# A change to a kernel

A Trainium2 kernel in raw Bass. Each change is traced through the code before it is run; then its result is given, and at the end why.

## The inputs

From the reference program:

~~~python
D_MODEL = 1024
BATCH = 1
SEQ = 512
DEPTH = 2
GRID_W = 64
MIX_WIDTH = 2 * D_MODEL
FOURIER_WIDTH = MIX_WIDTH // 2
N_FOURIER_GROUPS = 4
FOURIER_GROUP = FOURIER_WIDTH // N_FOURIER_GROUPS
ATTN_WIDTH = MIX_WIDTH - FOURIER_WIDTH
HEAD_DIM = 128
N_Q_HEADS = ATTN_WIDTH // HEAD_DIM
N_KV_HEADS = 2
Q_PER_KV = N_Q_HEADS // N_KV_HEADS
KV_WIDTH = N_KV_HEADS * HEAD_DIM
Q_BLOCK = 128
ROPE_THETA = 10000.0
ROPE_AXIS_DIM = HEAD_DIM // 2
RNN_WIDTH = MIX_WIDTH
N_RNN_BLOCKS = 16
RNN_BLOCK = RNN_WIDTH // N_RNN_BLOCKS
CONV_WIDTH = 4
CONV_LEFT = 2
RG_LRU_C = 8.0
NORM_EPS = 1e-6
EVEN_IN_WIDTH = 2 * FOURIER_WIDTH + ATTN_WIDTH + 2 * KV_WIDTH + ATTN_WIDTH
EVEN_SPLITS = (FOURIER_WIDTH,
               2 * FOURIER_WIDTH,
               2 * FOURIER_WIDTH + ATTN_WIDTH,
               2 * FOURIER_WIDTH + ATTN_WIDTH + KV_WIDTH,
               2 * FOURIER_WIDTH + ATTN_WIDTH + 2 * KV_WIDTH)
DEPTH_2 = 1
CHUNK = 64
EPS = 1e-6
GDN_HEADS = 8
GDN_DK = 128
def setup_inputs(seed=0):
    out = dict(first_inputs(seed))
    for name, value in second_inputs(seed + 1).items():
        if name != "x":
            out[name + "_2"] = value
    return out
def setup_inputs(seed=0):
    import zlib
    import numpy as np
    out = dict(_drawn_inputs(seed))
    spreads = {}
    factors = {'q_gain': 8.0,
     'k_gain': 4.675,
     'gate_a_b': 8.0,
     'gate_x_b': 5.785,
     'gdn_out_norm_w_2': 3.96,
     'hgrn_out_norm_w_2': 2.722,
     'norm_xattn_w_2': 5.196,
     'norm_mem_w_2': 5.15,
     'router_group_b_2': 64.0,
     'router_expert_b_2': 30.743,
     'final_norm_w_2': 7.628,
     'norm_ffn_w_2': 8.0}
    for name, (base, spread) in spreads.items():
        noise = np.random.default_rng([zlib.crc32(name.encode()), seed]).standard_normal(out[name].shape)
        drawn = base * np.exp(spread * noise) if base else spread * noise
        out[name] = jnp.asarray(drawn.astype(out[name].dtype))
    for name, factor in factors.items():
        out[name] = (out[name] * factor).astype(out[name].dtype)
    return out
~~~

## The kernel

This version passes the check below. Parts that the changes do not touch are left out, as marked.

~~~python
from contextlib import ExitStack
import numpy as np
import concourse.bass as bass
from concourse import mybir
F32 = mybir.dt.float32
F32R = mybir.dt.float32r
I32 = mybir.dt.int32
U32 = mybir.dt.uint32
ACT = mybir.ActivationFunctionType
ALU = mybir.AluOpType
AX = mybir.AxisListType
P = 128
SEQ = 512
NT = SEQ // P
D = 1024
# ... lines 16 to 24 left out
HEADS = 8
# ... lines 26 to 34 left out
NE = NG * EPG
# ... lines 36 to 38 left out
OVER = 2 * SEQ // BLK - 1
BLOCKS = NE + OVER
RAW = 4
# ... lines 42 to 48 left out
    half = GROUP // 2
    out["c_dft_c"] = (np.concatenate([np.cos(ang)[:, :half + 1], np.sin(ang)[:, 1:half]], 1) / np.sqrt(GROUP)).astype(np.float32)
    s = np.arange(SEQ)
    half = SEQ // 2
# ... lines 53 to 63 left out
    col = (s % grid_w).astype(np.float32)[:, None] * inv[None, :]
# ... lines 65 to 87 left out
def build(nc, io):
    ctx = ExitStack()
    sems = {}
    REUSED = {
# ... lines 92 to 135 left out
        "s_ope": ("y_done", KD),
        "s_ds": ("fw_done", KD),
        "l2_ss": ("par_T", 4),
        "g_cum": ("gate_done", 4 * RB),
        "router_in": ("h_saved", 16),
# ... lines 141 to 146 stand in the diff
        "e_in11": ("qkT_done", 3 * NT),
        "e_in12": ("qkT_act", 2 * NT),
        "e_in14": ("g_M32", 2 * HEADS),
        "e_in15": ("g_M64", 2 * HEADS),
        "e_in20": ("x_in1", 32),
# ... lines 152 to 165 left out
        "last_sum": ("rp_hi", RB // 4 + NT - 1),
        "last_added": ("rp_lo", RB // 4 + NT - 1),
# ... lines 168 to 178 left out
    def after(name, n):
        return sem(name), (REUSED[name][1] + n if name in REUSED else n)
    def sem(name):
        if name in REUSED:
            name = REUSED[name][0]
        if name not in sems:
            sems[name] = ctx.enter_context(nc.semaphore(name))
        return sems[name]
# ... lines 187 to 203 left out
        return nc.alloc_sbuf_tensor_at(name, shape, dtype, offset=regions + region * REG + at)
    masks = place("masks", [P, 11, P])
    ident, m_le, m_gt, m_addT, m_addS = (masks[:, k] for k in range(5))
# ... lines 207 to 217 left out
    rows_of = place("rows_of", [P, 2, BLOCKS + 1])
    rows_next = place("rows_next", [P, 2, OVER])
    row_now = place("row_now", [P, 2])
    assert cursor[0] <= 229344, cursor[0]
    psum = [ctx.enter_context(nc.psum_tensor(f"bank{b}", [P, 512], F32)) for b in range(8)]
# ... lines 223 to 230 left out
    units, panels = [], []
# ... lines 232 to 254 left out
    def two_panels(firsts, lasts, evac):
# ... lines 256 to 260 left out
        ids = []
# ... lines 262 to 290 left out
    TALL = pn["xr"][0]
# ... lines 292 to 307 left out
    resid = view("resid", 0, [P, NT, D])
    hT_hi, hT_lo = view("hT_hi", 1, [P, KD, SEQ], F32R), view("hT_lo", 2, [P, KD, SEQ], F32R)
    xs = view("xs", 3, [P, NT, D])
# ... lines 311 to 391 left out
    gdn_par = nc.alloc_sbuf_tensor_at("gdn_par", [P, 2, HEADS], F32, offset=rope_at + 3072)
# ... lines 393 to 408 left out
    before = scratch("before", [P, NT + 1, NE])
# ... lines 410 to 420 left out
    tok_of = scratch("tok_of", [BLK, BLOCKS + 1], I32)
    over = scratch("over", [P, OVER + 1], I32)
    hot_r = view("hot_r", 5, [P, 2 * NT, BLK], at=8192)
    hot_b = view("hot_b", 5, [P, 2 * NT, BLOCKS + 1], at=4096)
    hot_t = view("hot_t", 5, [P, 2 * NT, BLOCKS + 1], at=6144)
    SETS, PIECES = 3, 6
    pieces = [[raw[(len(units) + k) % RAW] for k in range(4)] + [view(f"piece0{4 + k}", 2, [P, 4, 512], at=8192 * k) for k in range(2)],
              [nc.alloc_sbuf_tensor_at(f"piece1{k}", [P, 4, 512], F32, offset=split_at + 8192 * k) for k in range(4)]
              + [view(f"piece1{4 + k}", 1, [P, 4, 512], at=8192 * k) for k in range(2)],
              [view(f"piece2{k}", (3, 4, 7)[k // 2], [P, 4, 512], at=8192 * (k % 2)) for k in range(6)]]
    xg = view("xg", 5, [BLK, D])
    xT = [view(f"xT{b}", 5, [P, KD, BLK], at=4096 + 2048 * b) for b in range(2)]
    gu_rows = view("gu_rows", 5, [P, FF // P, P], at=8192)
    silu_g, act_h = view("silu_g", 5, [P, FF // P, BLK], at=10240), view("act_h", 5, [P, FF // P, BLK], at=11264)
    ey_hi = [view(f"ey_hi{b}", 5, [P, 512], F32R, at=12288 + 2048 * b) for b in range(2)]
# ... lines 436 to 447 stand in the diff
    def col(c, n=1):
        return small[:, c:c + n]
    def pcol(c, n=1):
        return par[:, c:c + n]
    def f32(ap):
        return ap.bitcast(F32)
# ... lines 454 to 461 left out
        def link(self, ins):
            self(ins)
            self.wait()
# ... lines 465 to 472 left out
    for k in range(RAW):
        slot = (len(units) + k) % RAW
        REUSED[f"e_in0{k}"] = (f"raw_in{slot}", 16 * len(range(slot, len(units), RAW)))
    unit_free = {u["split"]: u["free"] for u in units}
    apart = {panels[pn["qkv2"][0]]["units"][0]: (view("w_hi_apart", 4, [P, 4, 512], F32R), view("w_lo_apart", 4, [P, 4, 512], F32R, at=8192))}
# ... lines 478 to 481 left out
    def row_parts(k):
        return [slice(0, SEQ)] if k else [slice(t * P, t * P + P) for t in range(NT)]
# ... lines 484 to 491 left out
    def at_row(name, t):
        if name == "final":
            return rows_at["final"] + 2 * t + 1
        if name == "mix":
            return rows_at["final"] + 2 * t + 2
        return rows_at[name] + t + 1
# ... lines 498 to 509 left out
    def _(sp):
        x_rows = io["x"][0].rearrange("(t p) d -> p t d", p=P)
        def x_tiles(ts):
            for t in ts:
                sp.dma_start(resid[:, t], x_rows[:, t]).then_inc(sem(f"x_in{t}"), 16)
        sp.dma_start(ident, io["c_masks"][0]).then_inc(sem("first_in"), 16)
        sp.dma_start(prow[G_EVEN:G_EVEN + KD, 0], io["even_norm"][0].rearrange("(r p) -> r p", p=P)).then_inc(sem("first_in"), 16)
        x_tiles((0, 1))
        for u in units:
# ... lines 519 to 521 left out
            if n >= RAW:
                sp.wait_ge(sem("lo_done"), units[n - RAW]["split"] + 1)
            dst = raw[s][:]
            if u["src"].shape[1] == KD:
                dst = dst.rearrange("p k (h n) -> p (k h) n", h=2)
            sp.dma_start(dst, u["src"]).then_inc(sem(f"raw_in{s}"), 16)
# ... lines 528 to 533 left out
        def fetch(e, ks):
            for k in ks:
                sp.dma_start(pieces[e % SETS][k][:], expert(e, k)).then_inc(after(f"e_in{e % SETS}{k}", 0)[0], 16)
        together(sp, 20)
        fetch(0, (4, 5))
        fetch(1, (4, 5))
        for k in range(RAW):
            sp.wait_ge(sem("lo_done"), units[len(units) - RAW + k]["split"] + 1)
            fetch(0, (k,))
        together(sp, 21)
        fetch(2, (5,))
        for m in (len(split_of) - 2, len(split_of) - 1):
            name, n = unit_free[m]
            sp.wait_ge(sem(name), n)
            fetch(1, range(2 * (m % SPL), 2 * (m % SPL) + 2))
        sp.wait_ge(*after("rt_pe", 1))
        fetch(2, (2, 3))
        sp.wait_ge(*after("rt_exp", 1))
        fetch(2, (4,))
        sp.wait_ge(sem("hn_saved"), 16 * 2)
        sp.wait_ge(*after("hnT_pe", KD))
        fetch(2, (0, 1))
        for e in range(SETS, NE):
            old = e - SETS
            sp.wait_ge(sem("gu_used"), 2 * old + 1)
            fetch(e, (0, 2))
            sp.wait_ge(sem("gu_used"), 2 * old + 2)
            fetch(e, (1, 3))
            sp.wait_ge(sem("d_used"), 2 * old + 1)
            fetch(e, (4,))
            sp.wait_ge(sem("d_used"), 2 * old + 2)
            fetch(e, (5,))
        n_over = sp.value_load(over[0:1, OVER:OVER + 1], min_val=0, max_val=OVER)
        with sp.If(n_over > 0):
            with sp.Fori(NE, BLOCKS) as b:
                e = sp.value_load(over[0:1, bass.ds(b - NE, 1)], min_val=0, max_val=NE - 1)
                sp.wait_ge(sem("d_used"), 2 * b)
# ... lines 571 to 580 stand in the diff
    def _(pool):
        def load(dst, src, name):
            pool.dma_start(dst, src).then_inc(sem(name), 16)
        def rows(r, k, src):
            n = src.shape[0]
            load(prow[r:r + n, k], src, "par_in")
        def vec(a):
            return a.rearrange("(r p) -> r p", p=P)
        rows(G_ODD, 0, vec(io["odd_norm"][0]))
        rows(G_MIX, 0, vec(io["norm_mix_w_2"][0]))
        rows(G_X, 0, vec(io["norm_xattn_w_2"][0]))
        rows(G_MEM, 0, vec(io["norm_mem_w_2"][0]))
        rows(CONV_B, 0, vec(io["conv_b"][0]))
        rows(LB, 0, io["hgrn_lb_2"].rearrange("l (r p) -> (l r) p", p=P))
        rows(LAM, 0, io["rglru_lambda"][0].rearrange("l (r p) -> (l r) p", p=P))
        rows(0, 1, io["conv_w"][0].rearrange("l (r p) -> (l r) p", p=P))
        rows(64, 1, io["gate_a_b"][0].rearrange("l r p -> (l r) p"))
        rows(96, 1, io["gate_x_b"][0].rearrange("l r p -> (l r) p"))
        rows(0, 2, io["conv_w_2"][0].rearrange("l (r p) -> (l r) p", p=P))
# ... lines 600 to 617 left out
        pool.wait_ge(sem("norm_rows"), at_row("odd", NT - 1))
        load(r_dram.rearrange("(t p) d -> p t d", p=P), resid[:], "resid_out")
        def gate_weights(blk):
            for g, w in enumerate(("gate_a_w", "gate_x_w")):
# ... lines 622 to 640 left out
        for f in range(2 * HEADS):
            if f % 2 == 0:
                pool.wait_ge(sem("silu2"), f // 2 + 1)
# ... lines 644 to 646 left out
        def part(e, dst, level):
# ... lines 648 to 650 left out
        for n in range(0, 2 * HEADS, 4):
            for e in range(4):
# ... lines 653 to 655 left out
                part(e, nm16[e][:, 1], 0).then_inc(sem("g_M16"), 1)
# ... lines 657 to 668 left out
            for e in range(4):
                part(e, below[e][:, 0], 1).then_inc(sem("g_M32"), 1)
            for e in range(4):
                part(e, below[e][:, 1], 2).then_inc(sem("g_M64"), 1)
# ... lines 673 to 690 left out
        last = panels[pn["br_b"][-1]]
# ... lines 692 to 699 left out
        pool.wait_ge(sem("norm_rows"), at_row("ffn", NT - 1))
# ... lines 701 to 720 left out
    def _(pe):
# ... lines 722 to 726 left out
        def gemm_unit(p, ui, act_in, feature, ntok=SEQ, js=None):
# ... lines 728 to 735 left out
            for j in js:
                for k in range(4):
                    kk = 4 * ui + k
                    ah, al = act_in(kk)
                    first, last = kk == 0, last_unit and k == 3
# ... lines 741 to 762 left out
        def turn(name, t, fs):
            pe.wait_ge(sem("norm_rows"), at_row(name, t))
# ... lines 765 to 790 left out
        pe.transpose(psum[0][:, 0:KD], prow[0:KD, 0], ident[0:KD, 0:KD]).then_inc(sem("par_T"), 1)
# ... lines 792 to 818 left out
        for k, n in enumerate((104, 128, 96)):
            pe.transpose(psum[5 + k][:, 0:n], prow[0:n, k], ident[0:n, 0:n]).then_inc(sem("par_T"), 1)
# ... lines 821 to 1081 left out
        last = panels[pn["qkv2"][-2]]
# ... lines 1083 to 1085 left out
        last = panels[pn["qkv2"][-1]]
# ... lines 1087 to 1091 left out
        for n in range(0, 2 * HEADS, 4):
# ... lines 1093 to 1113 left out
            if n == 0:
                pe.wait_ge(sem("silu2"), 3 * HEADS // 2 - 1)
                pe.wait_ge(*after("l2_mul", 2 * HEADS))
            if n == 12:
                pe.wait_ge(sem("silu2"), 3 * HEADS // 2)
# ... lines 1119 to 1209 left out
        last = panels[pn["i"][-1]]
        pe.wait_ge(sem("evac_act"), last["at"] + last["nj"])
        for h in range(HEADS):
# ... lines 1213 to 1215 left out
            tr.then_inc(sem("h_kdT"), 1)
# ... lines 1217 to 1279 left out
        last = panels[pn["mix_out"][0]]
        pe.wait_ge(sem("evac_dve"), last["at"] + last["nj"])
        for t in range(MEM // P):
            pe.wait_ge(sem("norm_rows"), at_row("mem", t))
# ... lines 1284 to 1293 left out
        for half in range(2):
# ... lines 1295 to 1326 left out
        last = panels[pn["xq"][0]]
# ... lines 1328 to 1354 left out
        first = 4 * (pn["xo"][0] % 2)
        def turn_ffn(t, fs):
            pe.wait_ge(sem("norm_rows"), at_row("ffn", t))
# ... lines 1358 to 1361 left out
        for half, p in enumerate(pn["xo"]):
# ... lines 1363 to 1368 left out
        for k in range(KD):
            pe.wait_ge(*after(("hnT_act", "hnT_dve")[k % 2], k // 2 + 1))
            for t in range(NT):
                mm = pe.matmul(psum[first][:, t * R:t * R + R], hnT[:, k, t * P:t * P + P], w_router[:, k], start=k + t == 0, stop=k + t == KD + NT - 2)
# ... lines 1373 to 1377 left out
        for n in range(2 * NT):
            for half in HALVES:
                mm = pe.matmul(psum[3][half, 0:BLOCKS + 1], hot_r[:, n], hot_t[:, n], start=n == 0, stop=n == 2 * NT - 1)
        mm.then_inc(sem("rt_pe"), 1)
        pe.wait_ge(*after("rt_taken", 3))
        for n in range(2 * NT):
            for half in HALVES:
                mm = pe.matmul(psum[5][half, 0:BLOCKS + 1], hot_r[:, n], hot_b[:, n], start=n == 0, stop=n == 2 * NT - 1)
        mm.then_inc(sem("rt_pe"), 1)
        def rows_T():
            for f in range(KD):
                rows = xg[:, 512 * (f // 4) + f % 4:512 * (f // 4) + 512:4]
                tr = pe.transpose(psum[X_BANK][:, f * BLK:f * BLK + BLK], rows, ident[0:BLK, 0:BLK])
            tr.then_inc(sem("x_T"), 1)
        def gate_up(w, x, arrived):
            for f in range(KD):
# ... lines 1394 to 1396 left out
                for half, rows in enumerate(HALVES):
                    mm = pe.matmul(psum[GU_BANK][rows], x[:, f], w[2 * half + f // 4][:, f % 4], start=f == 0, stop=f == KD - 1)
                if f % 4 == 3:
                    mm.then_inc(sem("gu_used"), 1)
        def acts_T():
            for k in range(FF // P):
                tr = pe.transpose(psum[H_BANK][:, k * P:k * P + P], gu_rows[:, k], ident)
            tr.then_inc(sem("h_T"), 1)
        def down(w, arrived):
            for k in range(FF // P):
                if k % 2 == 0:
                    arrived(4 + k // 2)
                for half, rows in enumerate(HALVES):
# ... lines 1410 to 1434 stand in the diff
                pe.wait_ge(sem("x_rows"), 16 * (e + 2))
# ... lines 1436 to 1442 stand in the diff
            down(pieces[e % SETS], lambda k: pe.wait_ge(*piece_in(e, k)))
        n_over = pe.value_load(over[0:1, OVER:OVER + 1], min_val=0, max_val=OVER)
        with pe.If(n_over > 0):
            with pe.Fori(NE, BLOCKS) as b:
                pe.wait_ge(sem("x_out"), b)
                pe.wait_ge(sem("x_rows"), 16 * b + 16)
                pe.matmul(psum[X_BANK][:, 0:BLK], xg[:, 0:512:4], ident[0:BLK, 0:BLK], start=True, stop=True)
                rows_T()
                pe.wait_ge(sem("x_out"), b + 1)
                gate_up(pieces[2], xT[0], lambda k: pe.wait_ge(after(f"e_in2{k}", 0)[0], 16 * b + (after(f"e_in2{k}", 16 * (NE // SETS + 1))[1] - 16 * NE)))
                pe.wait_ge(sem("gu_out"), b + 1)
                pe.matmul(psum[H_BANK][:, 0:P], gu_rows[:, 0], ident, start=True, stop=True)
                acts_T()
                pe.wait_ge(sem("e_prod"), b + 1)
# ... lines 1457 to 1470 stand in the diff
        next_hi = [0]
        def stage(wait=True):
            stage_n[0] += 1
            act.activation(mark_a[0:1, 0:1], mark_a[0:1, 1:2], ACT.Copy).then_inc(sem("act_stage"), 1)
            if wait:
                together(act, stage_n[0])
        def hi_to(m_end):
            while next_hi[0] < min(m_end, len(split_of)):
# ... lines 1479 to 1483 left out
                act.activation(split_to(m)[0][:], raw[n % RAW][:], ACT.Copy).then_inc(sem("hi_done"), 1)
                next_hi[0] += 1
        def gemm(ps, evac, ahead=SPL):
            for x, p in enumerate(ps):
                m0 = panels[p]["units"][0]
# ... lines 1489 to 1491 left out
                hi_to(m0 + len(panels[p]["units"]))
# ... lines 1493 to 1496 left out
            hi_to(panels[ps[-1]]["units"][-1] + 1 + ahead)
# ... lines 1498 to 1503 left out
        def to(dst, func=ACT.Copy, **kw):
            return lambda x, j, bank: act.activation(dst(x, j), bank[:], func, **kw)
        def square(name, src, t):
            act.activation((mem_xs if name == "mem" else normed[name])[:, t], src[:, t], ACT.Square,
                           accum_out=col(SS + t)).then_inc(sem("norm_ss"), 1)
        def root(name, t):
            act.wait_ge(sem("norm_var"), at_row(name, t))
            act.activation(col(RS + t), col(SS + t), ACT.Sqrt).then_inc(sem("norm_std"), 1)
        def norm_rows(name, src, tiles=range(NT), added=None):
            for t in tiles:
                if added:
                    act.wait_ge(sem("evac_dve"), panels[added]["evac_at"][t])
                square(name, src, t)
                root(name, t)
        def norm_T(name, g, hi, nt=NT):
            for f in range(KD):
                act.wait_ge(sem("norm_T"), feat_at[name] + (f | 1 if name == "mem" else f) + 1)
                bank = norm_bank(name, f)
                act.activation(hi[:, f], bank, ACT.Copy, scale=pcol(g + f)).then_inc(sem("norm_hi"), 1)
# ... lines 1523 to 1537 left out
        for g in (0, 1, 3):
            act.wait_ge(sem("z_done"), g + 1)
            for dst, src in z_parts(g):
                act.activation(dst, src, ACT.Copy).then_inc(sem("z_act"), 1)
# ... lines 1542 to 1546 left out
        act.activation(col(T1, 32), col(T0, 32), ACT.Exp, scale=-1.0).then_inc(sem("lam_exp"), 1)
# ... lines 1548 to 1583 left out
        for i in range(n_i):
# ... lines 1585 to 1587 left out
            act.activation(probs[i % 4][:], psum[4 + i % 4][:], ACT.Exp, bias=col(T0 + i % 32), scale=HD ** -0.5,
                           accum_out=col(SUMS + i)).then_inc(sem("at_exp"), 1)
# ... lines 1590 to 1628 left out
        def tanhs(b):
            if b < 2:
                act.wait_ge(sem("resid_out"), 16)
            for it, c in its_of(b):
                act.wait_ge(sem("gate_sig"), 2 * it + 1)
                act.activation(rt[:, it % 8], rr[:, it % 8], ACT.Tanh, scale=col(HALF + c)).then_inc(sem("rg_tanh"), 1)
        def exps(b):
            for it, c in its_of(b):
                act.wait_ge(sem("rg_tanh"), it + 1)
                act.activation(rr[:, it % 8], rr[:, it % 8], ACT.Exp, scale=col(DECAY + c)).then_inc(sem("rg_a"), 1)
# ... lines 1639 to 1647 left out
        first = panels[TALL]["units"][0]
# ... lines 1649 to 1694 left out
        for t in range(NT):
            act.wait_ge(sem("evac_dve"), panels[pn["odd_out"][-1]]["evac_at"][t])
            act.activation(squared[2 * t % 3][:], resid[:, t], ACT.Square, accum_out=col(SS + t)).then_inc(sem("norm_ss"), 1)
            act.wait_ge(sem("norm_rows"), at_row("final", t))
            act.activation(squared[(2 * t + 1) % 3][:], normed["mix"][:, t], ACT.Square, accum_out=col(T1 + t)).then_inc(sem("norm_ss"), 1)
            act.wait_ge(sem("norm_var"), at_row("mix", t))
            act.activation(col(T2 + t), col(T1 + t), ACT.Sqrt).then_inc(sem("norm_std"), 1)
            act.activation(col(RS + t), col(SS + t), ACT.Sqrt).then_inc(sem("norm_std"), 1)
        norm_T("mix", G_MIX, hT_hi)
        def conv2_base(n):
# ... lines 1705 to 1707 left out
            for j in range(2):
                f = 2 * n + j
                act.wait_ge(sem("panel_done"), tall_end(p, j))
                act.activation(qkvT[:, f], tall_bank(p, j)[:], ACT.Copy, scale=pcol(CONV2 + 72 + f)).then_inc(sem("conv2_base"), 1)
        def silu2(n):
# ... lines 1713 to 1715 left out
            act.activation(pair, pair, ACT.Silu).then_inc(sem("silu2"), 1)
# ... lines 1717 to 1740 left out
        def decays(n, es, slot, name):
            for e in es:
                act.wait_ge(*after(name, n + e + 1))
                for c in range(2):
                    k = (2 * (e % 2) + c) * HEADS + (n + e) // 2
                    ins = act.activation(gs[e][slot][:, c], gs[e][slot][:, c], ACT.Exp, bias=col((GG if slot == 1 else CUM) + k),
                                         scale=1.0 if slot == 1 else -1.0)
# ... lines 1748 to 1750 left out
        for n in range(3 * HEADS // 2):
# ... lines 1752 to 1768 left out
            if n == 3:
# ... lines 1770 to 1776 left out
                act.activation(col(T1, 32), col(T1, 32), ACT.Exp, scale=-1.0).then_inc(sem("g_act"), 1)
# ... lines 1778 to 1844 left out
        def branch(b, w_panels):
# ... lines 1846 to 1848 left out
            dst = merged if b == "a" else gate_b
# ... lines 1850 to 1867 left out
        def exps(hs):
            for h in hs:
                act.wait_ge(*after("h_q", h + 1))
                act.activation(hexp[:, h], hcum[:, h], ACT.Exp, scale=-1.0).then_inc(sem("h_en"), 1)
# ... lines 1872 to 1890 left out
        for h in H8:
            act.wait_ge(sem("h_kdT"), h + 1)
# ... lines 1893 to 1908 left out
        last = panels[pn["mix_out"][-1]]
# ... lines 1910 to 1930 left out
        for i in range(n_x):
# ... lines 1932 to 1934 left out
            act.activation(xprobs[i % 4][:], psum[4 + i % 4][:, 0:MEM], ACT.Exp, bias=col(T0 + i), scale=XD ** -0.5,
                           accum_out=col(SUMS + i)).then_inc(sem("xa_exp"), 1)
# ... lines 1937 to 1951 left out
        norm_rows("ffn", resid, added=pn["xo"][-1])
# ... lines 1953 to 1968 left out
        for e in range(NE):
# ... lines 1970 to 1977 left out
            act.activation(ey_hi[e % 2][:], psum[Y_BANK][:], ACT.Copy, scale=rows_of[:, 1, e:e + 1]).then_inc(sem("ey_hi"), 1)
        n_over = act.value_load(over[0:1, OVER:OVER + 1], min_val=0, max_val=OVER)
        with act.If(n_over > 0):
            with act.Fori(NE, BLOCKS) as b:
                act.wait_ge(sem("gu_used"), 2 * b)
                act.wait_ge(sem("x_T"), b + 1)
                x_out(xT[0])
                act.wait_ge(sem("gu_used"), 2 * b + 2)
                gu_out()
# ... lines 1987 to 1997 stand in the diff
        stage_n = [0]
        next_lo = [0]
        def stage(wait=True):
            stage_n[0] += 1
            dve.memset(mark_d[0:1, 0:1], 0.0).then_inc(sem("dve_stage"), 1)
            if wait:
                together(dve, stage_n[0])
        def lo_to(m_end):
            while next_lo[0] < min(m_end, len(split_of)):
                m = next_lo[0]
                dve.wait_ge(sem("hi_done"), m + 1)
                dve.tensor_tensor(split_to(m)[1][:], raw[split_of[m] % RAW][:], f32(split_to(m)[0][:]),
                                  ALU.subtract).then_inc(sem("lo_done"), 1)
                next_lo[0] += 1
        def gemm(ps, evac, ahead=SPL, before_last=None, read_last=True):
            for x, p in enumerate(ps):
                m0 = panels[p]["units"][0]
# ... lines 2015 to 2017 left out
                lo_to(m0 + len(panels[p]["units"]))
# ... lines 2019 to 2024 left out
            lo_to(panels[ps[-1]]["units"][-1] + 1 + ahead)
# ... lines 2026 to 2031 left out
        def add_to(dst):
            def evac(x, j, bank):
                d = dst[:, j, x * 512:x * 512 + 512]
                return dve.tensor_tensor(d, bank[:], d, ALU.add)
            return evac
        def variance(name, t):
            dve.wait_ge(sem("norm_ss"), at_row(name, t))
            dve.tensor_scalar(col(SS + t), col(SS + t), 1.0 / D, EPS, ALU.mult, ALU.add).then_inc(sem("norm_var"), 1)
        def scale(name, src, t, rows=None, gain=None):
            out = rows if rows is not None else (mem_xs if name == "mem" else normed[name])
            dve.wait_ge(sem("norm_std"), at_row(name, t))
            own.link(dve.reciprocal(col(RS + t), col(RS + t)))
            if gain is None:
                ins = dve.tensor_scalar(out[:, t], src[:, t], col(RS + t), None, ALU.mult)
            else:
                ins = dve.scalar_tensor_tensor(out[:, t], src[:, t], col(RS + t), gain[:], ALU.mult, ALU.mult)
            ins.then_inc(sem("norm_rows"), 1)
        def norm_rows(name, src, tiles=range(NT), add=None, **kw):
            for x, t in enumerate(tiles):
                if add:
                    add(t)
                if x:
                    scale(name, src, tiles[x - 1], **kw)
                variance(name, t)
            scale(name, src, tiles[-1], **kw)
        def norm_T(name, g, hi, lo, nt=NT):
            for f in range(KD):
                dve.wait_ge(sem("norm_hi"), feat_at[name] + (f | 1 if name == "mem" else f) + 1)
                bank = norm_bank(name, f)
                dve.scalar_tensor_tensor(lo[:, f], bank, pcol(g + f), f32(hi[:, f]), ALU.mult, ALU.subtract).then_inc(sem("norm_lo"), 1)
# ... lines 2062 to 2107 left out
        for dst, src in z_parts(2):
            dve.tensor_copy(dst, src).then_inc(sem("z_dve"), 1)
# ... lines 2110 to 2121 left out
        dve.tensor_tensor(col(T2, 8), pcol(LB, 8), pcol(LB + 8, 8), ALU.subtract).then_inc(sem("lb_diff"), 1)
# ... lines 2123 to 2139 left out
        last = panels[pn["qkv"][-1]]
# ... lines 2141 to 2147 left out
        for t in range(NT):
            if t in (1, 2):
                lo_to(next_lo[0] + 1)
            for buf, h0, n, gi in parts:
# ... lines 2152 to 2161 left out
                last = dve.tensor_tensor(x, rot1[:, 0:n], rot2[:, 0:n], ALU.add)
# ... lines 2163 to 2180 left out
        def head_lo(h):
            dve.wait_ge(sem("at_hi"), h + 1)
            dve.tensor_tensor(mixa_lo[:, h], agate[:, h], f32(mixa_hi[:, h]), ALU.subtract).then_inc(sem("at_lo"), 1)
# ... lines 2184 to 2209 left out
        def conv(i):
            for j in range(2):
# ... lines 2212 to 2219 left out
                tap(3, slice(0, SEQ - 1), slice(1, SEQ)).then_inc(sem("evac_dve"), 1)
# ... lines 2221 to 2239 left out
        def rnn_lo(k):
            for j, ts in enumerate(row_parts(k)):
                dve.wait_ge(sem("rp_hi"), k + NT if k else j + 1)
                dve.tensor_tensor(rp_lo[:, 4 * k:4 * k + 4, ts], rgate[:, 4 * k:4 * k + 4, ts], f32(rp_hi[:, 4 * k:4 * k + 4, ts]),
                                  ALU.subtract).then_inc(sem("rp_lo"), 1)
        first = panels[TALL]["units"][0]
# ... lines 2246 to 2289 left out
        def with_gain(t):
            dve.wait_ge(sem("evac_dve"), panels[pn["odd_out"][1]]["evac_at"][t])
            dve.tensor_tensor(xs_mix[:, t], resid[:, t], final_gain[:], ALU.mult).then_inc(sem("norm_rows"), 1)
        def first_variance(t):
            dve.wait_ge(sem("norm_ss"), at_row("final", t))
            own(dve.tensor_scalar(col(T3 + t), col(SS + t), EPS / D, EPS * EPS, ALU.mult, ALU.add))
            dve.tensor_scalar(col(SS + t), col(SS + t), 1.0 / D, EPS, ALU.mult, ALU.add).then_inc(sem("norm_var"), 1)
        def both_variances(t):
            dve.wait_ge(sem("norm_ss"), at_row("mix", t))
            own.wait()
            dve.scalar_tensor_tensor(col(T1 + t), col(T1 + t), 1.0 / D, col(T3 + t), ALU.mult, ALU.add).then_inc(sem("norm_var"), 1)
        def scale_mix(t):
            dve.wait_ge(sem("norm_std"), rows_at["final"] + 2 * t + 1)
            own.link(dve.reciprocal(col(T2 + t), col(T2 + t)))
            dve.tensor_scalar(xs_mix[:, t], xs_mix[:, t], col(T2 + t), None, ALU.mult).then_inc(sem("norm_rows"), 1)
        def scale_final(t):
            dve.wait_ge(sem("norm_std"), rows_at["final"] + 2 * t + 2)
            own.link(dve.reciprocal(col(RS + t), col(RS + t)))
            dve.scalar_tensor_tensor(resid[:, t], resid[:, t], col(RS + t), final_gain[:], ALU.mult, ALU.mult).then_inc(sem("h_rows"), 1)
# ... lines 2309 to 2371 left out
        def l2_inverse(a):
            dve.wait_ge(*after("l2_std", a + 1))
            dve.reciprocal(l2_rows[a][:], l2_rows[a][:]).then_inc(sem("l2_inv"), 1)
        def l2_scale(a, hs):
            dve.wait_ge(*after("l2_back", 16 * a + 16))
            dve.wait_ge(sem("silu2"), (a + 1) * HEADS // 2)
# ... lines 2378 to 2420 left out
        for n in range(3 * HEADS // 2):
# ... lines 2422 to 2431 left out
            if n == 1:
                dve.wait_ge(sem("ab_hi"), 1)
                dve.tensor_tensor(wab_lo[:], w_ab[:], f32(wab_hi[:]), ALU.subtract).then_inc(sem("ab_lo"), 1)
# ... lines 2435 to 2496 left out
        for t in range(NT):
            s_in, s_out = gstate[t % 2], gstate[(t + 1) % 2]
            for hg in range(2):
                hs = slice(4 * hg, 4 * hg + 4)
                if t:
                    dve.wait_ge(*after("s_ws", 2 * (t - 1) + hg + 1))
                    dve.wait_ge(*after("s_ds", 2 * (t - 1) + hg + 1))
                    dve.tensor_tensor(vnew[:, hs], u_tok[:, t, hs], psum[hg][:].rearrange("p (h d) -> p h d", d=P),
                                      ALU.subtract).then_inc(sem("s_v"), 1)
# ... lines 2506 to 2520 left out
        def branch(b, w_panels):
# ... lines 2522 to 2543 left out
            for f in range(KD):
# ... lines 2545 to 2547 left out
                dve.tensor_tensor(y_lo[:, f], psum[4 * (gate[1 - f // 4] % 2) + f % 4][:], f32(y_hi[:, f]), ALU.subtract).then_inc(sem("y_lo"), 1)
# ... lines 2549 to 2551 left out
            else:
# ... lines 2553 to 2556 left out
                def merged_lo(k):
                    dve.wait_ge(*after("mg_hi", k + 1))
                    dve.tensor_tensor(mg_lo[:, 4 * k:4 * k + 4], merged[:, 4 * k:4 * k + 4], f32(mg_hi[:, 4 * k:4 * k + 4]),
                                      ALU.subtract).then_inc(sem("mg_lo"), 1)
# ... lines 2561 to 2567 left out
        def scale_keys(hs):
# ... lines 2569 to 2571 left out
            for h in hs:
# ... lines 2573 to 2578 left out
                dve.tensor_tensor(cum, col(T0 + 8 * h, 8).unsqueeze(2).to_broadcast([P, SEQ // QC, QC]), cum, ALU.subtract).then_inc(sem("h_d"), 1)
# ... lines 2580 to 2583 left out
        last = panels[pn["f"][-1]]
# ... lines 2585 to 2595 left out
        last = panels[pn["q"][-1]]
# ... lines 2597 to 2601 left out
        dve.wait_ge(sem("h_kdT"), HEADS)
# ... lines 2603 to 2645 left out
        def xhead_lo(h, cs=range(2)):
            for c in cs:
                dve.wait_ge(*after("xa_hi", 2 * h + c + 1))
                dve.tensor_tensor(xo_lo[:, 2 * h + c], psum[2 + c][:], f32(xo_hi[:, 2 * h + c]),
                                  ALU.subtract).then_inc(sem("xa_lo"), 1)
# ... lines 2651 to 2705 left out
        dve.tensor_tensor(logits[:, :, 0:NG], logits[:, :, 0:NG], bc(g_max, NG), ALU.subtract).then_inc(sem("rt_exp"), 1)
# ... lines 2707 to 2709 left out
        dve.tensor_tensor(weight[:, 1], v2, v1, ALU.subtract).then_inc(sem("rt_exp"), 1)
# ... lines 2711 to 2718 left out
        pos, _, first, further, r = per_t[0:5]
# ... lines 2720 to 2744 left out
        own.link(dve.tensor_tensor(start[:], total[:], extra[:], ALU.subtract))
        own.link(dve.tensor_tensor(picks, taken, start[:].unsqueeze(1).to_broadcast([P, 2 * NT, NE]), ALU.mult))
        own.link(dve.tensor_reduce(first[:], picks, AX.X, ALU.add))
        crossed(further[:], pos[:], 2 * NT, 1)
        own(dve.scalar_tensor_tensor(r[:], further[:], float(-BLK), pos[:], ALU.mult, ALU.add))
        own.link(dve.tensor_tensor(first[:], first[:], further[:], ALU.add))
        own.link(dve.scalar_tensor_tensor(first[:], first[:], NE - 1.0, eid[:], ALU.add, ALU.subtract))
        own.link(dve.scalar_tensor_tensor(first[:], further[:], 0.5, first[:], ALU.is_gt, ALU.mult))
        own.link(dve.tensor_tensor(first[:], first[:], eid[:], ALU.add))
        for hot, ids, n in ((hot_r, r, BLK), (hot_b, first, BLOCKS + 1)):
            wide = [P, 2 * NT, n]
            own(dve.tensor_tensor(hot[:], iota[:, 0:n].unsqueeze(1).to_broadcast(wide), ids[:].unsqueeze(2).to_broadcast(wide), ALU.is_equal))
# ... lines 2757 to 2761 left out
        dve.tensor_scalar(tok_of[:], psum[3][0:BLK, 0:BLOCKS + 1], float(NOBODY), row_end[0:BLK], ALU.add, ALU.min).then_inc(sem("tok_there"), 1)
# ... lines 2763 to 2768 left out
        own(dve.tensor_scalar(rows_of[:, 0], psum[3][:, 0:BLOCKS + 1], float(NOBODY), None, ALU.add))
        dve.wait_ge(*after("rt_pe", 4))
        own(dve.tensor_copy(rows_of[:, 1], psum[5][:, 0:BLOCKS + 1]))
# ... lines 2772 to 2774 left out
        def add_rows(t, half, bank, name):
            r = resid[:, t, 512 * half:512 * half + 512]
            dve.tensor_tensor(r, psum[bank][:], r, ALU.add).then_inc(sem(name), 1)
        def added_rows(e, ts):
            for t in ts:
# ... lines 2780 to 2800 stand in the diff
                dve.tensor_copy(row_now[:].unsqueeze(2), rows_of[:, :, NE:NE + 1]).then_inc(sem("row_moved"), 1)
                dve.tensor_copy(rows_next[:], rows_of[:, :, NE + 1:]).then_inc(sem("row_moved"), 1)
# ... lines 2803 to 2824 stand in the diff
          "mem_2", "norm_mix_w_2", "w_in_2", "conv_w_2", "gdn_a_log_2", "gdn_dt_bias_2", "gdn_out_norm_w_2",
          "hgrn_lb_2", "hgrn_out_norm_w_2", "w_branch_a_2", "w_branch_b_2", "w_out_2", "norm_xattn_w_2",
          "norm_mem_w_2", "xattn_wq_2", "xattn_wkv_2", "xattn_wo_2", "norm_ffn_w_2", "router_group_w_2",
          "router_group_b_2", "router_expert_w_2", "router_expert_b_2", "expert_w_gate_2", "expert_w_up_2",
          "expert_w_down_2", "final_norm_w_2"]
# ... lines 2830 to 2841 left out
~~~

## The check

Each version is built for the chip and then run in the instruction-level simulator with its race detector on. The run must end, and the outputs must be finite and agree with the reference within bounds. A version can fail by a data race, a semaphore race, a deadlock, NaN or inf, wrong values, a read of memory that it has not written, or a refusal by the build. The simulator fills memory that was never written with NaN and refuses most reads of bytes that still belong to an earlier tile.

## Change 1, to the kernel above

~~~diff
--- before.py
+++ after.py
@@ -141,6 +141,7 @@
         "last_in": ("h_back", 16),
         "late_in": ("dft_in", 96),
         "out_saved": ("x_in0", 48),
+        "last_ss": ("h_kdT", HEADS),
         "final_in": ("rope_in", 16),
         "e_in04": ("x_in3", 80),
         "e_in10": ("y_odd", KD),
@@ -436,12 +437,18 @@
     ey_lo = [view(f"ey_lo{b}", 6, [P, 512], F32R, at=2048 * b) for b in range(2)]
     e_sel = [view(f"e_sel{b}", 6, [P, SEQ], F32R, at=4096 + 2048 * b) for b in range(2)]
     iota_tok = small[:, 784 - SEQ:]
+    PAIR = NE - 2
+    raw_at = 16512 + 8192 * ((len(units) + 1) % RAW)
+    over_hi, over_lo, over_sel = (nc.alloc_sbuf_tensor_at(n, [P, 512], F32R, offset=raw_at + 2048 * k)
+                                  for k, n in enumerate(("over_hi", "over_lo", "over_sel")))
     GU_BANK, X_BANK, H_BANK, Y_BANK = 0, 1, 2, 3
     last_bank = ((4, 5), (6, 7), (0, 1), (2, 3))
+    FROM_BANK = 2
     last_gain = nc.alloc_sbuf_tensor_at("last_gain", [P, D], F32, offset=rope_at)
     G_EVEN, G_ODD, G_MIX, G_X, G_MEM, CONV_B, LB, LAM = 0, 8, 16, 24, 32, 40, 56, 72
     CONV_W, GATE_AB, GATE_XB, CONV2 = PAR1, PAR1 + 64, PAR1 + 96, PAR2
     SS, RS, DECAY, HALF, LBC, OML, ST, SUMS = 0, 4, 8, 40, 72, 80, 96, 136
+    LAST_SS = 100
     T0, T1, T2, T3 = 200, 232, 264, 296
     ABC, GG, BETA, NBETA, CUM, ECUM, EREST, SB, ELAST, PICK, DEC8 = 328, 392, 424, 456, 488, 520, 552, 584, 616, 648, 712
     qk_gain = small[:, ABC:ABC + 2 * HD].rearrange("p (k d) -> p k d", d=HD)
@@ -571,10 +578,15 @@
                 for k in range(PIECES):
                     sp.dma_start(pieces[2][k][:], expert(e, k)).then_inc(after(f"e_in2{k}", 0)[0], 16)
         out = io["out"][0].rearrange("(t p) d -> p t d", p=P)
-        for t in range(NT):
+        for t in range(FROM_BANK):
             sp.wait_ge(sem("norm_rows"), at_row("last", t))
             sp.dma_start(out[:, t], resid[:, t]).then_inc(sem("out_saved"), 16)
-        sp.wait_ge(*after("out_saved", 16 * NT))
+        for t in range(FROM_BANK, NT):
+            for half in range(2):
+                c = slice(512 * half, 512 * half + 512)
+                sp.wait_ge(sem("norm_rows"), at_row("last", FROM_BANK) + 2 * (t - FROM_BANK) + half)
+                sp.dma_start(out[:, t, c], resid[:, t, c]).then_inc(sem("out_saved"), 16)
+        sp.wait_ge(*after("out_saved", 16 * (2 * NT - FROM_BANK)))
     def raw_arrived(eng, n):
         eng.wait_ge(sem(f"raw_in{n % RAW}"), 16 * (n // RAW + 1))
     @block.gpsimd
@@ -1410,25 +1422,32 @@
                     mm = pe.matmul(psum[Y_BANK][rows], act_h[:, k], w[4 + k // 2][:, 2 * (k % 2) + half], start=k == 0, stop=k == FF // P - 1)
                 if k % 2:
                     mm.then_inc(sem("d_used"), 1)
-        def sums(b, t, banks, name):
-            for part, y in enumerate((ey_hi[b], ey_lo[b])):
+        def sums(y_parts, sel, t, banks, name=None, first=True, last=True):
+            for part, y in enumerate(y_parts):
                 for half, rows in enumerate(HALVES):
-                    mm = pe.matmul(psum[banks[half]][:], e_sel[b][rows, t * P:t * P + P], y[rows], start=part == 0, stop=part == 1)
-                    if part:
+                    mm = pe.matmul(psum[banks[half]][:], sel[rows, t * P:t * P + P], y[rows],
+                                   start=first and part == 0, stop=last and part == 1)
+                    if part and name:
                         mm.then_inc(sem(name), 1)
+        def of(e):
+            return (ey_hi[e % 2], ey_lo[e % 2]), e_sel[e % 2]
         def sum_rows(e, t):
             banks = (4 + 2 * (t % 2), 5 + 2 * (t % 2))
             if t == 0:
                 pe.wait_ge(sem("ey_lo"), e + 1)
             if 8 * e + 2 * t - 2 > 0:
                 pe.wait_ge(sem("y_added"), 8 * e + 2 * t - 2)
-            sums(e % 2, t, banks, "y_sum")
+            sums(*of(e), t, banks, "y_sum")
         pe.wait_ge(sem("x_rows"), 16)
         rows_T()
         for e in range(NE):
             pe.wait_ge(sem("x_out"), e + 1)
             gate_up(pieces[e % SETS], xT[e % 2], lambda k: pe.wait_ge(*piece_in(e, k)))
-            if e:
+            if e == NE - 1:
+                pe.wait_ge(sem("ey_lo"), NE - 1)
+                pe.wait_ge(sem("y_added"), 8 * (NE - 1))
+                sums(*of(PAIR), 0, last_bank[0], last=False)
+            elif e:
                 sum_rows(e - 1, 0)
                 sum_rows(e - 1, 1)
             if e + 1 < NE:
@@ -1436,7 +1455,10 @@
                 rows_T()
             pe.wait_ge(sem("gu_out"), e + 1)
             acts_T()
-            if e:
+            if e == NE - 1:
+                sums(*of(PAIR), 1, last_bank[1], last=False)
+                sums(*of(PAIR), 2, last_bank[2], last=False)
+            elif e:
                 sum_rows(e - 1, 2)
                 sum_rows(e - 1, 3)
             pe.wait_ge(sem("e_prod"), e + 1)
@@ -1457,14 +1479,19 @@
                 down(pieces[2], lambda k: pe.wait_ge(after(f"e_in2{k}", 0)[0], 16 * b + (after(f"e_in2{k}", 16 * (NE // SETS + 1))[1] - 16 * NE)))
                 pe.wait_ge(sem("ey_lo"), b + 1)
                 for t in range(NT):
-                    pe.wait_ge(sem("y_added"), 8 * b + 2 * t - 10)
-                    sums(0, t, (4 + 2 * (t % 2), 5 + 2 * (t % 2)), "y_sum")
-            pe.wait_ge(sem("y_added"), 8 * (BLOCKS - 1))
+                    pe.wait_ge(sem("y_added"), 8 * b + 2 * t - 18)
+                    sums((over_hi, over_lo), over_sel, t, (4 + 2 * (t % 2), 5 + 2 * (t % 2)), "y_sum")
+            pe.wait_ge(sem("y_added"), 8 * (BLOCKS - 2))
+            for t in range(NT - 1):
+                sums(*of(PAIR), t, last_bank[t], last=False)
         pe.wait_ge(sem("ey_lo"), NE)
         for t in range(NT):
-            if t < 2:
-                pe.wait_ge(sem("y_added"), 8 * (NE - 1) + 2 * t - 2)
-            sums((NE - 1) % 2, t, last_bank[t], "last_sum")
+            if t >= FROM_BANK:
+                for half in range(2):
+                    pe.matmul(psum[last_bank[t][half]][:], ident, resid[:, t, 512 * half:512 * half + 512], start=t == NT - 1, stop=False)
+            if t == NT - 1:
+                sums(*of(PAIR), t, last_bank[t], first=False, last=False)
+            sums(*of(NE - 1), t, last_bank[t], "last_sum", first=False)
     @block.scalar
     def _(act):
         stage_n = [0]
@@ -1987,11 +2014,18 @@
                 act.wait_ge(sem("h_T"), b + 1)
                 silu_of_gate()
                 act.wait_ge(sem("d_used"), 2 * b + 2)
-                act.activation(ey_hi[0][:], psum[Y_BANK][:], ACT.Copy, scale=row_now[:, 1:2]).then_inc(sem("ey_hi"), 1)
+                act.activation(over_hi[:], psum[Y_BANK][:], ACT.Copy, scale=row_now[:, 1:2]).then_inc(sem("ey_hi"), 1)
         act.activation(mark_a[0:1, 0:1], mark_a[0:1, 1:2], ACT.Sqrt)
         for t in range(NT):
-            act.wait_ge(*after("last_added", 2 * t + 2))
-            norm_rows("last", resid, (t,))
+            if t < FROM_BANK:
+                act.wait_ge(*after("last_added", 2 * t + 2))
+                square("last", resid, t)
+            else:
+                for half in range(2):
+                    act.wait_ge(*after("last_sum", 2 * t + half + 1))
+                    act.activation(xs[:, t, 512 * half:512 * half + 512], psum[last_bank[t][half]][:], ACT.Square,
+                                   accum_out=col(SS + t) if half else col(LAST_SS + t)).then_inc(sem("norm_ss" if half else "last_ss"), 1)
+            root("last", t)
     @block.vector
     def _(dve):
         own = Chain(dve, "dve_own")
@@ -2780,21 +2814,21 @@
                 for half in range(2):
                     dve.wait_ge(sem("y_sum"), 8 * e + 2 * t + half + 1)
                     add_rows(t, half, 4 + 2 * (t % 2) + half, "y_added")
-        def select(b, ids):
-            dve.tensor_scalar(e_sel[b][:], iota_tok, ids, None, ALU.is_equal).then_inc(sem("e_sel"), 1)
-        def rest(b, weights):
-            dve.scalar_tensor_tensor(ey_lo[b][:], psum[Y_BANK][:], weights, f32(ey_hi[b][:]), ALU.mult, ALU.subtract).then_inc(sem("ey_lo"), 1)
+        def select(dst, ids):
+            dve.tensor_scalar(dst[:], iota_tok, ids, None, ALU.is_equal).then_inc(sem("e_sel"), 1)
+        def rest(lo, hi, weights):
+            dve.scalar_tensor_tensor(lo[:], psum[Y_BANK][:], weights, f32(hi[:]), ALU.mult, ALU.subtract).then_inc(sem("ey_lo"), 1)
         for e in range(NE):
-            if e:
+            if 0 < e < NE - 1:
                 added_rows(e - 1, (0, 1))
             dve.wait_ge(sem("e_silu"), e + 1)
             product()
-            if e:
+            if 0 < e < NE - 1:
                 added_rows(e - 1, (2, 3))
-            select(e % 2, rows_of[:, 0, e:e + 1])
+            select(e_sel[e % 2], rows_of[:, 0, e:e + 1])
             dve.wait_ge(sem("ey_hi"), e + 1)
             dve.wait_ge(sem("e_sel"), e + 1)
-            rest(e % 2, rows_of[:, 1, e:e + 1])
+            rest(ey_lo[e % 2], ey_hi[e % 2], rows_of[:, 1, e:e + 1])
         n_over = dve.value_load(over[0:1, OVER:OVER + 1], min_val=0, max_val=OVER)
         with dve.If(n_over > 0):
             with dve.Fori(NE, BLOCKS) as b:
@@ -2803,22 +2837,38 @@
                 dve.wait_ge(sem("row_moved"), 3 * b - 3 * NE + 2)
                 dve.tensor_copy(rows_of[:, :, NE:BLOCKS], rows_next[:]).then_inc(sem("row_moved"), 1)
                 dve.wait_ge(sem("row_moved"), 3 * b - 3 * NE + 3)
-                select(0, row_now[:, 0:1])
+                select(over_sel, row_now[:, 0:1])
                 dve.wait_ge(sem("e_sel"), b + 1)
                 dve.wait_ge(sem("e_silu"), b + 1)
                 product()
                 dve.wait_ge(sem("ey_hi"), b + 1)
-                rest(0, row_now[:, 1:2])
+                rest(over_lo, over_hi, row_now[:, 1:2])
                 for t in range(NT):
                     for half in range(2):
-                        dve.wait_ge(sem("y_sum"), 8 * b + 2 * t + half - 7)
+                        dve.wait_ge(sem("y_sum"), 8 * b + 2 * t + half - 15)
                         add_rows(t, half, 4 + 2 * (t % 2) + half, "y_added")
         dve.wait_ge(*after("last_in", 16))
-        def last_add(t):
+        def last_sums(t):
             for half in range(2):
                 dve.wait_ge(*after("last_sum", 2 * t + half + 1))
                 add_rows(t, half, last_bank[t][half], "last_added")
-        norm_rows("last", resid, add=last_add, rows=resid, gain=last_gain)
+        for t in range(FROM_BANK):
+            last_sums(t)
+            if t:
+                scale("last", resid, t - 1, rows=resid, gain=last_gain)
+            variance("last", t)
+        scale("last", resid, FROM_BANK - 1, rows=resid, gain=last_gain)
+        for t in range(FROM_BANK, NT):
+            dve.wait_ge(sem("norm_ss"), at_row("last", t))
+            dve.wait_ge(*after("last_ss", t - FROM_BANK + 1))
+            own.link(dve.tensor_tensor(col(SS + t), col(SS + t), col(LAST_SS + t), ALU.add))
+            variance("last", t)
+            dve.wait_ge(sem("norm_std"), at_row("last", t))
+            own.link(dve.reciprocal(col(RS + t), col(RS + t)))
+            for half in range(2):
+                c = slice(512 * half, 512 * half + 512)
+                dve.scalar_tensor_tensor(resid[:, t, c], psum[last_bank[t][half]][:], col(RS + t), last_gain[:, c],
+                                         ALU.mult, ALU.mult).then_inc(sem("norm_rows"), 1)
     ctx.close()
 INPUTS = ["x", "even_norm", "even_w_in", "fourier_w", "q_gain", "k_gain", "even_w_out", "odd_norm", "odd_w_in",
           "conv_w", "conv_b", "gate_a_w", "gate_a_b", "gate_x_w", "gate_x_b", "rglru_lambda", "odd_w_out", "final_norm",
~~~

### Trace

1. The hunks, in order.
- REUSED gains `last_ss`, on semaphore `h_kdT` with base HEADS.
- `PAIR`, `over_hi/over_lo/over_sel` (6 KiB in a raw slot), `FROM_BANK = 2` and `LAST_SS = 100` are new names.
- SP output: tiles 0 and 1 whole, tiles 2 and 3 in halves, with `out_saved` waited to 16·6.
- PE `sums` takes operands and start/stop flags.
- PE expert loop: at e == NE-1, expert NE-2 goes into `last_bank` instead of through `sum_rows`.
- PE overflow: `y_added` offsets change from -10 to -18 and from BLOCKS-1 to BLOCKS-2; the PAIR sums are replayed.
- PE tail: the residual enters through `ident` for tiles 2 and 3.
- ACT: overflow writes `over_hi`; the last squares read PSUM for tiles 2 and 3.
- DVE: `added_rows` only for 0 < e < NE-1; overflow offsets move from -7 to -15; the last norm is rewritten.

2. `last_ss`. PE raises `h_kdT` once per head: `tr.then_inc(sem("h_kdT"), 1)`, HEADS in all. ACT waits `h + 1` and DVE waits `HEADS`, both long before the tail. ACT later adds one for tile 2 and one for tile 3, and DVE waits HEADS+1 and HEADS+2. The base fits.

3. SP output. Does the half-tile count match? DVE raises `norm_rows` once for each of tiles 0 and 1, then twice per later tile. Given `at_row` = base + t + 1, SP waits base+3, +4, +5, +6 for tiles 2 and 3, which are the third to sixth increments. Six DMAs of 16 give 96 = 16·(2·4-2). This closes.

4. `y_added` in ordinary experts. Each `add_rows` raises it by one, so an expert gives 4 tiles × 2 halves = 8. What base does it have? `sum_rows` waits `8 * e + 2 * t - 2`. For e=0, t=2 that is 2, the adds of tile 0, whose banks 4 and 5 are about to be rewritten. For e=1, t=0 it is 6, which is tiles 0 to 2 of expert 0. The base is therefore zero, and after expert k is added the count is 8(k+1).

5. DVE's total under the new conditions. First trip, e=0: no add. e=1: `added_rows(0, (0, 1))` and later `(2, 3)`, count 8. A middle trip e leaves 8e. At e=NE-2: `added_rows(NE-3, ...)`, count 8·(NE-2). At e=NE-1 the condition `if 0 < e < NE - 1` is false for both calls, so nothing is added. The greatest count before the overflow block is 8·(NE-2).

6. PE at e == NE-1. Its new lines are:
`pe.wait_ge(sem("ey_lo"), NE - 1)`
`pe.wait_ge(sem("y_added"), 8 * (NE - 1))`
Can DVE ever reach 8·(NE-1) here? Expert NE-2's sums go to `last_bank` with no name, so they raise no `y_sum`, and DVE has no add for that expert. The count stops eight short. The only other printed increments of `y_added` are in DVE's overflow loop, after the expert loop. The tail's `add_rows` uses the name `last_added`, which maps to `rp_lo`.

7. Could the overflow adds supply the missing eight? DVE must first finish e=NE-1. There it waits `e_silu` at NE. ACT's silu for that expert follows the `h_T` of expert NE-1, as the overflow block's ACT order shows (`act.wait_ge(sem("h_T"), b + 1)` then `silu_of_gate()`); ACT's lines inside the expert loop are left out. PE issues that `acts_T()` after the wait of step 6 in its own stream. Independently of those left-out lines, `rest` needs `ey_hi` at NE, hence Y_BANK from `down` of expert NE-1, also behind PE's wait. DVE waits on PE and PE waits on DVE.

8. Is the wait consistent with the rest of the diff? The overflow wait `8 * b + 2 * t - 18` at b=NE, t=0 is 8·(NE-2)-2, the count with tile 3 of expert NE-3 still pending. The closing wait `8 * (BLOCKS - 2)` equals 8·(NE-2) plus 8 per overflow block. Both use the total of step 5, so the wait of step 6 disagrees with them by one expert. No reading of the base reconciles all three.

9. The remaining places, supposing that wait were passed. Banks: PAIR tile 0 goes to 4,5, tile 1 to 6,7, tile 2 to 0,1. Tile 2's sums come after `gu_out` at NE and after `x_out` at NE, so the evacuations of banks 0 and 1 are signalled before PE overwrites them. Tile 3 takes banks 2,3 after `ey_lo` at NE, which DVE raises once it has read Y_BANK; bank 2's activation read precedes it through `e_silu` and `product`.

10. Accumulation flags. Tiles 0 to 2 begin with `first=True, last=False`, and the tail continues with `first=False`. Tile 2's identity matmul has `start=t == NT-1`, false, so it adds. Tile 3 starts on the identity matmul, then adds PAIR, then NE-1. Each bank holds a single open group, which meets the Trainium skill's PSUM rule that a first matmul clears the bits of its bank and quadrants.

11. Buffers. `e_sel[PAIR % 2]` and its `ey` pair must survive expert NE-1. The parities of NE-2 and NE-1 differ, so trip NE-1 writes the other buffers. Overflow uses `over_*`, so the pair also survives there. The offset 16512 of the raw slots rests on left-out lines.

12. Last norm. ACT squares the two halves into `LAST_SS + t` and `SS + t`, raising `last_ss` and `norm_ss`. DVE waits both, adds through `own.link`, then calls `variance`; ACT's `root` waits `norm_var`. The final `scalar_tensor_tensor` has one PSUM tensor, `last_gain` in SBUF and a pointer scalar, which is legal. Whether columns 102 and 103 are still in use by `ST` rests on left-out lines.

13. Weighing. The wait `y_added >= 8 * (NE - 1)` at e == NE-1 is unsatisfiable on every schedule, because DVE stops at 8·(NE-2) and its next adds depend on PE. It stands before any of the new PSUM groups, so it is met before every other suspicion. The forecast is that PE stops there in the last expert, ACT and DVE starve behind it, and the run does not end.

Verdict before the run: it deadlocks (chance of passing: 3 in 100).

### Result

The version deadlocked.

~~~text
DeadlockException: Deadlock detected!
simulate(): machine quiescent with 41 timeline(s) still parked — deadlock:
  core 0 I-12815: parked on SemWait { wait: SyncWait { sync_type: semaphore, id: 228, ant_name: Some("y_added"), wait_mode: sem_ge_imm, wait_value: Some(248), wait_reg: None }, receive_overhead_ns: 29 }
  core 0 I-1553
~~~

## Trying a fix

Step 6 found it. The message's `y_added` with wait value 248 is PE's `8 * (NE - 1)`, so NE is 32; step 5's total is 240. The wait needs 240, the adds of expert NE-3. The message is cut after `I-1553`; the other printed `y_added` offsets agree.

~~~diff
--- before.py
+++ after.py
@@ -1446,5 +1446,5 @@
             if e == NE - 1:
                 pe.wait_ge(sem("ey_lo"), NE - 1)
-                pe.wait_ge(sem("y_added"), 8 * (NE - 1))
+                pe.wait_ge(sem("y_added"), 8 * (NE - 2))
                 sums(*of(PAIR), 0, last_bank[0], last=False)
             elif e:
~~~

DVE reaches 240 in trip NE-2 without needing anything from PE's last trip, and those adds are the last readers of banks 4 to 7 and writers of `resid` before the pair's sums. So the wait ends and still guards the banks. The risk is a second fault in the tail, never reached so far: left-out lines decide whether columns 102 and 103, `xs` and the raw slot are free. Passing is likely. Chance of passing: 88 in 100.

The patched version passed the check.

The run confirms the cure: with the wait at `8 * (NE - 2)` the check passes, though the version was not run on a chip. The wait still covers the adds that read banks 4 to 7. It asks for a smaller count than before, so no order is added, and nothing of the change is given up. The forecast's doubts about columns 102 and 103, `xs` and the raw slot were guesses at left-out lines; no fault showed there. The output shown does not say whether the overflow loop ran.

## Why change 1 failed

A wait for at least a count can end only if that many increments can come without anything behind the wait itself. Before the change, DVE's `if e:` still added expert NE-2 in the last trip, so 8·(NE-1) could be reached, and PE's tail waited for `8 * (NE - 1) + 2 * t - 2` before its sums of tiles 0 and 1 into `last_bank`. A chip would hang too: the Trainium skill's debugging page lists unsatisfiable semaphore waits among the causes of hangs. That is not run.

The trace in hindsight. The forecast before the first run was right. Steps 5 and 6 decided it, and the deadlock at 248 together with the pass at 240 fits the base of `y_added` taken in step 4.

Step 10 is false in "Each bank holds a single open group". With n_over > 0, `gate_up` starts in bank 0 while tile 2's PAIR group is open there, bank 1 gets `X_BANK` work, and overflow `sums` start in banks 4 to 7, which hold tiles 0 and 1. By the code, the later replay begins with `first=True`. The patched version keeps these lines and passed, but the output shown does not say whether that path was taken.

Part of steps 7, 9, 11 and 12 rested on left-out lines.

To carry over. When a change takes work off a counted path, recount the semaphore's total at each wait on it, the waits the change itself adds included. Here the overflow waits were shifted by one expert and the new wait was not.
